# A change to a kernel

A Trainium2 kernel in raw Bass. Each change is traced through the code before it is run; then its result is given, and at the end why.

## The inputs

From the reference program:

~~~python
D_MODEL = 1024
BATCH = 1
SEQ = 256
DEPTH = 2
N_HEADS = 16
HEAD_DIM = D_MODEL // N_HEADS
ATTN_W = N_HEADS * HEAD_DIM
DIL_PAIRS = ((128, 1), (512, 4), (2048, 16))
N_DIL = len(DIL_PAIRS)
BLOCK = 128
KV_RANK = 256
N_IDX_HEADS = 8
IDX_DIM = 64
TOPK_MAX = 256
N_MEM = 256
N_CROSS_HEADS = 4
CROSS_HEAD_DIM = 64
CROSS_WIDTH = N_CROSS_HEADS * CROSS_HEAD_DIM
REL_BUCKETS = 32
REL_MAX_DIST = 2048
D_FF_DENSE = 2816
N_EXPERTS = 8
TOP_K_EXPERTS = 2
D_FF_EXPERT = 3584
RMS_EPS = 1e-6
NEG_INF = -1e30
A_IN = N_DIL * ATTN_W + 2 * ATTN_W + CROSS_WIDTH
B_IN = ATTN_W + KV_RANK + N_IDX_HEADS * IDX_DIM + IDX_DIM + N_IDX_HEADS + CROSS_WIDTH
OUT_IN = ATTN_W + CROSS_WIDTH
N_EVEN = (DEPTH + 1) // 2
N_ODD = DEPTH // 2
kernel_name = "hybrid_dilated_dsa_moe_decoder"
_drawn_inputs = setup_inputs
def setup_inputs(seed: int = 0) -> dict:
    key = jax.random.key(seed)
    ks = iter(jax.random.split(key, 32))
    nrm = lambda shape, fan_in: jax.random.normal(next(ks), shape, jnp.float32) * (fan_in ** -0.5)
    gain = lambda shape: 1.0 + 0.02 * jax.random.normal(next(ks), shape, jnp.float32)
    D = D_MODEL
    return {
        "x": jax.random.normal(next(ks), (BATCH, SEQ, D), jnp.float32),
        "mem": jax.random.normal(next(ks), (BATCH, N_MEM, D), jnp.float32),
        "rel_bias": 0.2 * jax.random.normal(next(ks), (REL_BUCKETS, N_HEADS), jnp.float32),
        "mem_norm": gain((D,)),
        "final_norm": gain((D,)),
        "mixer_norm": gain((DEPTH, D)),
        "ffn_norm": gain((DEPTH, D)),
        "w_mem_kv": nrm((DEPTH, D, 2 * CROSS_WIDTH), D),
        "w_out": nrm((DEPTH, OUT_IN, D), OUT_IN),
        "even_w_in": nrm((N_EVEN, D, A_IN), D),
        "even_w_gate": nrm((N_EVEN, D, D_FF_DENSE), D),
        "even_w_up": nrm((N_EVEN, D, D_FF_DENSE), D),
        "even_w_down": nrm((N_EVEN, D_FF_DENSE, D), D_FF_DENSE),
        "odd_w_in": nrm((N_ODD, D, B_IN), D),
        "odd_kv_norm": gain((N_ODD, KV_RANK)),
        "odd_w_uk": nrm((N_ODD, KV_RANK, N_HEADS, HEAD_DIM), KV_RANK),
        "odd_w_uv": nrm((N_ODD, KV_RANK, N_HEADS, HEAD_DIM), KV_RANK),
        "odd_w_router": nrm((N_ODD, D, N_EXPERTS), D),
        "odd_w_gate": nrm((N_ODD, N_EXPERTS, D, D_FF_EXPERT), D),
        "odd_w_up": nrm((N_ODD, N_EXPERTS, D, D_FF_EXPERT), D),
        "odd_w_down": nrm((N_ODD, N_EXPERTS, D_FF_EXPERT, D), D_FF_EXPERT),
    }
def setup_inputs(seed=0):
    import zlib
    import numpy as np
    out = dict(_drawn_inputs(seed))
    spreads = {}
    factors = {'mem_norm': 4.842, 'final_norm': 2.879, 'odd_kv_norm': 3.261}
    for name, (base, spread) in spreads.items():
        noise = np.random.default_rng([zlib.crc32(name.encode()), seed]).standard_normal(out[name].shape)
        drawn = base * np.exp(spread * noise) if base else spread * noise
        out[name] = __import__('jax').numpy.asarray(drawn.astype(out[name].dtype))
    for name, factor in factors.items():
        out[name] = (out[name] * factor).astype(out[name].dtype)
    return out
~~~

## The kernel

This version passes the check below. Parts that the changes do not touch are left out, as marked.

~~~python
import math
from contextlib import ExitStack
import numpy as np
import concourse.bass as bass
from concourse import mybir
F32 = mybir.dt.float32
F32R = mybir.dt.float32r
I32 = mybir.dt.int32
U32 = mybir.dt.uint32
ALU = mybir.AluOpType
ACT = mybir.ActivationFunctionType
P = 128
D = 1024
DC = D // P
SEQ = 256
TT = SEQ // P
HEADS, HD = 16, 64
PAIRS = HEADS // 2
XPAIRS = 2
NPAIR = PAIRS + XPAIRS
# ... lines 21 to 34 left out
FE = 3584
WIDE = 1024
NT = -(-FE // WIDE)
FTS = [min(WIDE, FE - WIDE * j) for j in range(NT)]
CAP = 128
EXTRA = 2 * SEQ // (CAP + 1)
NPASS = EXPERTS + EXTRA
COLS = NPASS + 1
RING = 7
# ... lines 44 to 50 stand in the diff
C_ID, C_MASK, C_TRI, C_ONES, C_IOTA, C_HOT = 0, 128, 1152, 1280, 1408, 1540
C_TOK, C_ROW = 1536, 1538
C_N = C_HOT + 384
G_MEM, G_MIX0, G_FFN0, G_MIX1, G_FFN1, G_KV, G_N = 0, 8, 16, 24, 32, 40, 42
# ... lines 55 to 93 left out
LAST_TOKENS = last_unit("up", NT - 1)
FFN = [("gate", 0), ("up", 0)]
for _c in range(1, FC):
    FFN += [("gate", _c), ("up", _c), ("down", _c - 1)]
# ... lines 98 to 103 stand in the diff
        last, loaded = [None] * SLOTS, [0] * SLOTS
        def add(key, slot, loads=1):
            self.at[key] = len(self.slot)
            loaded[slot] += loads
            self.previous.append(last[slot])
            self.loads.append(loaded[slot])
            last[slot] = len(self.slot)
            self.slot.append(slot)
        for n in range(8):
            add(("mem", n), (n + 4) % SLOTS)
        for l in range(2):
# ... lines 115 to 124 stand in the diff
                for n in range(8):
                    add(("idx", n), n % SLOTS, 2 if n == IDX_KEY else 1)
        add(("router", 0), SLOTS - 1)
        self.count = len(self.slot)
U = Units()
BASE = U.count
assert all(U.slot[BASE - SLOTS + u] == u for u in range(SLOTS)) and PASS_UNITS % SLOTS == 0
def along(i, first, values):
    if isinstance(i, int):
        return values[i - first]
    step = values[1] - values[0]
    assert all(b - a == step for a, b in zip(values, values[1:]))
    return i * step + (values[0] - first * step)
class Pair:
    def __init__(self, l, idx, par, span=None):
        self.l, self.idx, self.par = l, idx, par
        self.span = [idx] if span is None else list(span)
        self.g = 2 * idx + par
        gs = [2 * i + par for i in self.span]
        self.cross = gs[0] >= PAIRS
        self.nbr = 1 if self.cross or l else NBR
        self.kind = "cross" if self.cross else ("even", "odd")[l]
        self.mats = 1 if self.cross else self.nbr + 2
        self.gs = gs
    def value(self, f):
        return along(self.idx, self.span[0], [f(g) for g in self.gs])
    def unit(self, m):
        return [U.at[("pair", self.l, g, m)] for g in self.gs]
    def before(self):
        full = (NBR + 2, 3)[self.l]
        return self.value(lambda g: full * g if g <= PAIRS else full * PAIRS + g - PAIRS)
    def bank(self, m):
        full = (NBR + 2, 3)[self.l]
        g = self.gs[0]
        return 3 + ((full * g if g <= PAIRS else full * PAIRS + g - PAIRS) + m) % 2
def pair_at(l, g):
    return Pair(l, g // 2, g % 2)
def steps(l, engine, one):
    last = PAIRS // 2 - 3
    span = range(0, last + 1)
    with engine.Fori(0, last + 1) as i:
        for par in range(2):
            now = Pair(l, i, par, span)
            nxt = Pair(l, i + (par + 1) // 2, (par + 1) % 2, [k + (par + 1) // 2 for k in span])
            aft = Pair(l, i + 1, par, [k + 1 for k in span])
            one(now, nxt, aft)
    for g in range(2 * (last + 1), NPAIR):
        one(pair_at(l, g), *(pair_at(l, h) if h < NPAIR else None for h in (g + 1, g + 2)))
def build(nc, x, mem, rel_bias, gains, final_norm, consts, w_mem_kv, w_out, even_w_in, even_w_gate,
# ... lines 174 to 182 left out
    w_o = (rows(w_out[0]), rows(w_out[1]))
# ... lines 184 to 198 left out
    with ExitStack() as ctx:
# ... lines 200 to 203 left out
        ps = ctx.enter_context(nc.psum_tensor("ps", [P, 8, 512], F32))
        big = sb("big", [P, RING * HALF])
# ... lines 206 to 211 left out
        X = sb("X", [P, TT, D])
        XH = sb("XH", [P, TT, D])
# ... lines 214 to 292 left out
        s_raw = [sem(f"raw_in{s}") for s in range(SLOTS)]
        s_hi, s_lo, s_used = map(sem, ("unit_hi", "unit_lo", "unit_used"))
        names = ("evacuated", "turned_v", "values", "scores", "scores_read", "masked", "max", "exp",
                 "added", "summed", "third_left", "third_read", "probs", "probs_turned", "probsT", "mixed", "mix_hi", "mix_lo", "dve_rden")
        s_at = [{n: sem(f"{n}{l}") for n in names} for l in range(2)]
# ... lines 298 to 317 left out
        def views(pair, hh):
            n0 = SEQ if pair.cross else P
# ... lines 320 to 324 left out
        def score_columns(pair, hh, t, b0, b1):
            if pair.nbr == 1:
                n0 = SEQ if pair.cross else P
                src = ps[:, hh, (0, n0)[t]:(n0, n0 + SEQ)[t]]
            elif t == 0:
                src = ps[:, hh, b0 * P:b1 * P]
            elif b1 <= 2:
                src = ps[:, (2, 7)[hh], b0 * SEQ:b1 * SEQ]
            else:
                src = ps[:, pair.bank(pair.nbr), hh * SEQ:(hh + 1) * SEQ]
# ... lines 335 to 342 stand in the diff
            return pr[:, 512 * hh:512 * hh + (512 if pair.cross else CAUSAL)]
        def probs_turned(pair, hh):
            second = selm[:, :] if pair.kind == "even" else zq[:, 0:512]
            return (pts[:, :], second)[hh]
        def norm_bank(c):
            return ps[:, (0, 1, 5, 6)[c % 4], 0:SEQ]
        def mem_bank(l, values):
            return ps[:, ((3, 4), (2, 7))[l][values], :]
# ... lines 351 to 356 left out
        def width(pair, m):
            return RC * P if pair.kind == "odd" and m > 0 else UNIT
        def ring_slot(i):
# ... lines 360 to 369 stand in the diff
        def _(sp):
            def load(i, first, units, src, n=UNIT):
                prev = [U.previous[u] for u in units]
                if prev[0] is not None:
                    sp.wait_ge(s_lo, along(i, first, [p + 1 for p in prev]))
                slot = U.slot[units[0]]
                dst = raw[slot][:, 0:n].rearrange("p (c n) -> p c n", c=src.shape[1])
                sp.dma_start(dst, src).then_inc(s_raw[slot], 16)
            def mat(pair, m):
                l, g = pair.l, pair.g
                if pair.cross:
                    col = (Q_X, O_X)[l] + (g - PAIRS) * P
# ... lines 382 to 385 left out
            def load_pair(pair):
                for m in range(pair.mats):
                    load(pair.idx, pair.span[0], pair.unit(m), mat(pair, m), width(pair, m))
            def stream_loads(l):
                span = range(1, PAIRS // 2)
                load_pair(pair_at(l, 0))
                load_pair(pair_at(l, 1))
# ... lines 393 to 402 stand in the diff
            for t in range(TT):
                sp.dma_start(XH[:, t, :], mem_d[:, t, :]).then_inc(s_mem[t], 16)
            sp.dma_start(ident, consts[:, C_ID:C_ID + P]).then_inc(s_idn, 16)
# ... lines 406 to 412 left out
            def ffn_load(i, first, ns):
                kind, c0 = FFN[ns[0]]
                c = along(i, first, [FFN[n][1] for n in ns])
                src = ffn_w[kind][:, bass.ds(c, 1), :] if kind == "down" else ffn_w[kind][:, :, bass.ds(c * P, P)]
                load(i, first, [U.at[("ffn", n)] for n in ns], src)
# ... lines 418 to 427 left out
            for half in range(2):
                dst = raw[U.slot[u]].rearrange("p (c n) -> p c n", c=DC)[:, :, half * HD:(half + 1) * HD]
                sp.dma_start(dst, w_in[1][:, :, O_KI:O_KI + HD]).then_inc(s_raw[U.slot[u]], 16)
            for n in range(4):
                load(0, 0, [U.at[("idx", IDX_Q + n)]], w_in[1][:, :, O_QI + n * P:O_QI + (n + 1) * P])
            load(0, 0, [U.at[("idx", IDX_W)]], w_in[1][:, :, O_WI:O_WI + IDX_HEADS], NARROW)
            for n in range(2):
                load(0, 0, [U.at[("idx", IDX_C + n)]], w_in[1][:, 4 * n:4 * n + 4, O_C:O_C + RANK])
            stream_loads(1)
            def half_load(i, e):
                kind, j, q = ORDER[2 * i]
                if kind == "down":
                    src = expert_w[kind][:, bass.ds(e * (FE // P) + j * WIDE // P + q, 2), :]
                else:
                    n = HALF // FTS[j]
                    src = expert_w[kind][:, bass.ds(e * DC + q * n // 2, n), j * WIDE:j * WIDE + FTS[j]]
                s = ring_slot(i)
                dst = ring[s].rearrange("p (c n) -> p c n", c=src.shape[1])
                sp.dma_start(dst, src).then_inc(s_ring[s], 16)
            def half_free(i, before):
                sp.wait_ge(s_lo, before + 2 * (i - RING) + 2)
            load(0, 0, [U.at[("router", 0)]], w_router, NARROW)
            sp.wait_ge(s_at[1]["scores_read"], 2 * PAIRS + 1)
# ... lines 451 to 458 left out
            sp.wait_ge(s_at[1]["mixed"], 2 * NPAIR + 1)
# ... lines 460 to 478 left out
        def _(pool):
# ... lines 480 to 484 left out
            src = ebuf.rearrange("h (o j) -> h o j", o=1).broadcast_to([HEADS, COPIES, 384])
            pool.dma_start(scratch.rearrange("p h j -> h p j"), src).then_inc(s_scrw, 16)
# ... lines 487 to 493 left out
            def mask_pair(g, par, first):
                if not first:
                    pool.wait_ge(s_at[0]["probs"], 2 * g - 2)
                for b in range(NBR):
                    m = con[:, C_MASK + b * 256:C_MASK + (b + 1) * 256].rearrange("p (o s) -> p o s", o=1)
                    nc.gpsimd.tensor_tensor(bmp[:, par, :, b, :], bias[:, bass.ds(2 * g, 2), :],
                                            m.broadcast_to([P, 2, 256]), ALU.add).then_inc(s_bm, 1)
            mask_pair(0, 0, True)
            mask_pair(1, 1, True)
            with pool.Fori(1, PAIRS // 2) as i:
                for par in range(2):
                    mask_pair(2 * i + par, par, False)
            def save(rows, tile, count):
# ... lines 507 to 516 left out
            with pool.Fori(0, n_pass) as p:
# ... lines 518 to 520 left out
                pool.indirect_dma_start(sum_rows, bass.IndirectOffsetOnAxis(ap=row_now[:, 0:1], axis=0), ysb, None,
                                        compute_op=ALU.add).then_inc(s_put, 16)
# ... lines 523 to 529 left out
        def _(pe):
            mm, tr = nc.tensor.matmul, nc.tensor.transpose
            def mm3(dst, a, b, start, stop, **kw):
                mm(dst, a[0], b[0], start=start, stop=False, **kw)
                mm(dst, a[0], b[1], start=False, stop=False, **kw)
                return mm(dst, a[1], b[0], start=False, stop=stop, **kw)
            def split(i, first, units, c, n=UNIT):
                pe.wait_ge(s_lo, along(i, first, [u + 1 for u in units]))
# ... lines 538 to 554 left out
            def product(dst, w, src, kc, norm=None):
                for c in range(kc):
                    if norm is not None:
                        pe.wait_ge(s_nlo, DC * norm + c + 1)
                    last = mm3(dst, part(w, A_, c, A_), part(src, A_, c, A_), c == 0, c == kc - 1)
                last.then_inc(s_used, 1)
            def project(pair, m, norm=None):
                S = s_at[pair.l]
# ... lines 563 to 575 stand in the diff
                for t in range(TT):
                    last = tr(value_bank(pair)[:, tok(t)], vT[:, tok(t)], ident)
                last.then_inc(S["turned_v"], 1)
            def keys(pair):
                return kx[:, pair.l * XPAIRS + pair.gs[0] - PAIRS, :] if pair.cross else kT[:, pair.par, :]
            def scores(pair):
                S = s_at[pair.l]
                pe.wait_ge(S["evacuated"], pair.before() + (1 if pair.cross else pair.nbr + 1))
                pe.wait_ge(S["scores_read"], 2 * pair.g + 1)
                k = keys(pair)
                if pair.nbr == 1:
                    turns = [[(0, 0), (1, 0)]] * 2
                else:
                    turns = [[(1, 2), (0, 0), (0, 1), (0, 2), (1, 0), (1, 1)], [(1, 0), (0, 0), (0, 1), (0, 2), (1, 1), (1, 2)]]
                for i in range(len(turns[0])):
                    for hh in range(2):
                        t, b = turns[hh][i]
                        r = slice(HD * hh, HD * hh + HD)
                        if (hh, b) == (1, 2) and t:
                            pe.wait_ge(S["third_left"], pair.g + 1)
                        last = mm(score_columns(pair, hh, t, b, b + 1)[:, 0, :], qT[r, pair.par, b, tok(t)],
                                  k[r, 0:SEQ if pair.cross or t else P], start=True, stop=True)
                        if (hh, b) == (0, 2) and t:
                            last.then_inc(S["third_left"], 1)
                        if i == len(turns[0]) - 1:
                            last.then_inc(S["scores"], 1)
# ... lines 602 to 608 stand in the diff
                    last = tr(turned(pair, hh)[:, tok(b)], probs(pair, hh)[:, tok(a)], ident)
                last.then_inc(S["probs_turned"], 1)
            def mix(pair):
                S = s_at[pair.l]
                pe.wait_ge(S["probsT"], 2 * pair.g + 3)
                pe.wait_ge(S["mix_lo"], pair.g + 1)
                if not pair.cross:
                    pe.wait_ge(S["values"], pair.g + 1)
                v = (vx[:, pair.l * XPAIRS + pair.gs[0] - PAIRS, :, :] if pair.cross else vN[:, :, :])
                for t in range(TT):
                    for hh in range(2):
                        h = slice(HD * hh, HD * hh + HD)
                        n0 = 0 if pair.cross else P * t
                        last = mm(ps[h, 6, n0:SEQ], v[:, t, h], probs_turned(pair, hh)[:, SEQ * t:SEQ * (t + 1) - n0],
                                  start=(t == 0), stop=(t == TT - 1))
                        if t == TT - 1:
# ... lines 625 to 631 stand in the diff
                    for hf in range(2):
                        last = mm3(out_banks(t)[:, hf, :], part(MS, A_, ch, tok(t)),
                                   part(w, A_, 0, slice(hf * 512, (hf + 1) * 512)), ch == 0, ch == NPAIR - 1,
                                   skip_group_check=True)
                    if ch == NPAIR - 1 and t == 0:
                        last.then_inc(s_row0, 1)
                last.then_inc(s_used, 1)
            def step(now, nxt, aft):
# ... lines 640 to 649 stand in the diff
                p(1)
# ... lines 651 to 658 stand in the diff
                pe.sem_inc(s_at[l]["mixed"], 1)
                pe.sem_inc(s_at[l]["probs_turned"], 1)
                first = pair_at(l, 0)
                for m in range(first.mats):
                    project(first, m, norm if m == 0 else None)
                    if m == 0 and behind_queries is not None:
                        behind_queries()
                if l == 0:
# ... lines 667 to 673 stand in the diff
            pe.wait_ge(s_idn, 16)
            norm_turn(NORM_MEM)
            for n in range(8):
                l, q = n // 4, n % 4
# ... lines 678 to 680 left out
                for k in range(2):
# ... lines 682 to 684 left out
                    for j in range(XPAIRS):
                        mm3(mem_bank(l, 0)[:, j * SEQ:(j + 1) * SEQ], part(w, A_, k, tok(j)), part(MS, A_, c, A_),
                            c == 0 and j == 0, c == DC - 1, skip_group_check=True)
                    for t in range(TT):
                        last = mm3(mem_bank(l, 1)[:, t * SEQ:(t + 1) * SEQ], part(MS, A_, c, tok(t)),
                                   part(w, A_, k, slice(XPAIRS * P, 2 * XPAIRS * P)),
# ... lines 691 to 697 left out
            def ffn_unit(i, first, ns, start=False, stop=False, norm=None):
                kind, c0 = FFN[ns[0]]
                c = along(i, first, [FFN[n][1] for n in ns])
                w = split(i, first, [U.at[("ffn", n)] for n in ns], 1 if kind == "down" else DC)
# ... lines 702 to 714 left out
                product(ps[:, (4 if kind == "gate" else 6) + par, 0:SEQ], w, HS, DC, norm)
            ffn_unit(0, 0, [0], norm=NORM_FFN0)
# ... lines 717 to 727 left out
            product(ps[:, 2, 0:SEQ], w, HS, DC, NORM_MIX1)
            def narrow(u, sb_count):
                product(ps[0:8, 7, 0:SEQ], split(0, 0, [u], DC, NARROW), HS, DC, NORM_FFN1 if sb_count == 2 else None)
# ... lines 731 to 735 left out
            for j in range(4):
                w = split(0, 0, [U.at[("idx", IDX_Q + j)]], DC)
                product(ps[:, 3 + j // 2, (j % 2) * SEQ:(j % 2 + 1) * SEQ], w, HS, DC)
# ... lines 739 to 808 left out
            def expert_unit(u, p):
                kind, j, q = ORDER[u]
                pe.wait_ge(s_lo, PASS_UNITS * p + BASE + u + 1)
                slot = u % SLOTS
# ... lines 813 to 861 left out
        def _(act):
            A = nc.scalar.activation
            def hi(i, first, units, n=UNIT):
                slot = U.slot[units[0]]
                act.wait_ge(s_raw[slot], along(i, first, [16 * U.loads[u] for u in units]))
                prev = [U.previous[u] for u in units]
                if prev[0] is not None:
# ... lines 869 to 875 stand in the diff
                if k == NORM_MEM:
                    act.wait_ge(s_one, 1)
                    A(small[:, 56:57], small[:, 57:58], ACT.Sqrt)
                elif k == NORM_MIX0:
# ... lines 880 to 885 left out
                for t in range(TT):
# ... lines 887 to 890 left out
                    last = A((z, pr)[t][:, 0:D], src[:, t, :], ACT.Square, accum_out=ss[:, t:t + 1])
# ... lines 892 to 894 left out
            def norm_hi(k):
                act.wait_ge(s_gns, 16)
                dst = m_hi if k == NORM_MEM else h_hi
                for c in range(DC):
                    act.wait_ge(s_ntr, DC * k + c + 1)
                    A(dst[:, c, :], norm_bank(c), ACT.Copy,
                      scale=gn[:, GCOL[k] + c:GCOL[k] + c + 1]).then_inc(s_nhi, 1)
            def evac(pair, m):
                S = s_at[pair.l]
                if pair is None or m >= pair.mats:
                    return
                act.wait_ge(s_used, along(pair.idx, pair.span[0], [u + 1 for u in pair.unit(m)]))
                if not (isinstance(pair.g, int) and pair.g < 2):
                    act.wait_ge(S["mixed"], 2 * pair.g - 1)
# ... lines 909 to 915 stand in the diff
                if pair.kind == "even" and hh:
                    act.wait_ge(S["summed"], 2 * pair.g + 1)
                zv, pv, n0 = views(pair, hh)
# ... lines 919 to 921 left out
            def probsT(pair, hh):
                S = s_at[pair.l]
                act.wait_ge(S["probs_turned"], 2 * pair.g + hh + 2)
                act.wait_ge(S["mixed"], 2 * pair.g + 1)
                n = 512 if pair.cross else CAUSAL
                nc.scalar.copy(probs_turned(pair, hh)[:, 0:n], turned(pair, hh)[:, 0:n]).then_inc(S["probsT"], 1)
            def step(now, nxt, aft):
                S = s_at[now.l]
                def e(m):
                    if nxt is not None and m < nxt.mats:
                        evac(nxt, m)
                def values():
                    if not now.cross:
                        act.wait_ge(S["turned_v"], now.g + 1)
# ... lines 936 to 963 stand in the diff
                    hi_mat(aft, 1)
                    hi_mat(aft, 2)
                    outs(hi, now, 2)
                act.wait_ge(S["mixed"], 2 * now.g + 3)
                nc.scalar.copy(m_hi[:, bass.ds(now.g, 1), :].rearrange("p o n -> p (o n)"), ps[:, 6, 0:SEQ]).then_inc(S["mix_hi"], 1)
                outs(hi, now, 3)
            def stream(l, done):
                act.sem_inc(s_at[l]["probsT"], 1)
                a, b = pair_at(l, 0), pair_at(l, 1)
                for m in range(done, a.mats):
                    hi_mat(a, m)
                for m in range(a.mats):
                    evac(a, m)
                    hi_mat(b, m)
# ... lines 978 to 980 left out
            nc.scalar.copy(ebuf, ps[0:HEADS, 2, 0:384]).then_inc(s_eb, 1)
            hi(0, 0, [U.at[("mem", 0)]])
            norm_hi(NORM_MEM)
            def mem_out(l):
                act.wait_ge(s_used, U.at[("mem", 4 * l + 3)] + 1)
                two = slice(XPAIRS * l, XPAIRS * (l + 1))
                nc.scalar.copy(kx[:, two, :].rearrange("p j n -> p (j n)"), mem_bank(l, 0)).then_inc(s_me, 1)
                nc.scalar.copy(vx[:, two, :, :], mem_bank(l, 1).rearrange("p (t j n) -> p j t n", t=TT, j=XPAIRS)).then_inc(s_me, 1)
            for n in range(1, 4):
                hi(0, 0, [U.at[("mem", n)]])
            norm_stats(NORM_MIX0)
            for n in range(4, SLOTS):
                hi(0, 0, [U.at[("mem", n)]])
            mem_out(0)
            norm_hi(NORM_MIX0)
            for n in range(SLOTS, 8):
                hi(0, 0, [U.at[("mem", n)]])
            for m in range(3):
                hi_mat(pair_at(0, 0), m)
# ... lines 1000 to 1003 left out
            for n in range(4, SLOTS):
                hi(0, 0, [U.at[("ffn", n)]])
            norm_hi(NORM_FFN0)
            def silu(i, first, ns):
# ... lines 1008 to 1010 left out
                c = along(i, first, [FFN[n][1] for n in ns])
                act.wait_ge(s_used, along(i, first, [U.at[("ffn", n)] + 1 for n in ns]))
# ... lines 1013 to 1015 left out
            def after_unit(n):
                return U.at[("ffn", n)] + SLOTS
            for n in range(8):
                silu(0, 0, [n])
                hi(0, 0, [after_unit(n)])
            span = range(1, FFN_LOOPS - 1)
            with act.Fori(1, FFN_LOOPS - 1) as i:
                for k in range(6):
                    ns = [2 + 6 * b + k for b in span]
                    silu(i, 1, ns)
                    hi(i, 1, [after_unit(n) for n in ns])
            for n in range(2 + 6 * (FFN_LOOPS - 1), len(FFN)):
                silu(0, 0, [n])
                if n < len(FFN) - 1:
                    hi(0, 0, [after_unit(n)])
            norm_stats(NORM_MIX1)
            hi(0, 0, [U.at[("idx", IDX_W)]], NARROW)
            norm_hi(NORM_MIX1)
            for n in range(SLOTS, 8):
                hi(0, 0, [U.at[("idx", n)]])
            def narrow_out(u, count):
                act.wait_ge(s_used, u + 1)
                nc.scalar.copy(nar, ps[0:8, 7, 0:SEQ]).then_inc(s_nar, 1)
            act.wait_ge(s_used, U.at[("idx", IDX_KEY)] + 1)
            nc.scalar.copy(kiT[:, :], ps[:, 2, 0:SEQ])
            for j in range(2):
                act.wait_ge(s_used, U.at[("idx", IDX_Q + 2 * j + 1)] + 1)
                nc.scalar.copy(qiT[:, 2 * j:2 * j + 2, :].rearrange("p a n -> p (a n)"), ps[:, 3 + j, :]).then_inc(s_qie, 1)
# ... lines 1044 to 1049 left out
            hi_mat(pair_at(1, 0), 0)
# ... lines 1051 to 1054 left out
            hi_mat(pair_at(1, 0), 1)
            hi_mat(pair_at(1, 0), 2)
# ... lines 1057 to 1062 left out
            hi(0, 0, [U.at[("router", 0)]], NARROW)
# ... lines 1064 to 1066 left out
            def expert_hi(u, p, before=None):
                i, slot = u // 2, u % SLOTS
                s = ring_slot(i)
                act.wait_ge(s_ring[s], 16 * (HALVES // RING * p + i // RING + 1))
                act.wait_ge(s_used, PASS_UNITS * p + BASE + u - SLOTS + 1)
                nc.scalar.copy(w_hi[:, slot, :], ring[s][:, (u % 2) * UNIT:(u % 2 + 1) * UNIT]).then_inc(s_hi, 1)
# ... lines 1073 to 1083 left out
            def hidden_hi(j, p):
                act.wait_ge(s_ht, NT * p + j + 1)
                n = FTS[j]
                nc.scalar.copy(e_hi[:, j % 2, :, :].rearrange("p k n -> p (k n)")[:, 0:n],
# ... lines 1088 to 1096 left out
            with act.Fori(0, n_pass) as p:
                for u in range(PASS_UNITS):
                    v = u - SLOTS
# ... lines 1100 to 1116 left out
        def _(dve):
            V = nc.vector
            def rest(dst, src, lead):
                return V.tensor_tensor(dst, src, lead.bitcast(F32), ALU.subtract)
            def lo(i, first, units, n=UNIT):
                slot = U.slot[units[0]]
# ... lines 1123 to 1129 stand in the diff
                                              op0=ALU.mult, op1=ALU.subtract)
            def norm_rows(k):
                src = XH if k == NORM_MEM else X
                dve.wait_ge(s_ss, k + 1)
                V.tensor_scalar(ms, ss, 1.0 / D, EPS, ALU.mult, ALU.add).then_inc(s_ms, 1)
# ... lines 1135 to 1139 left out
                for t in range(TT):
                    V.tensor_scalar(XH[:, t, :], src[:, t, :], rstd[:, t:t + 1], None, ALU.mult).then_inc(s_xh, 1)
# ... lines 1142 to 1147 left out
            def read_scores(pair, hh, t, b0, b1):
                zv, pv, n0 = views(pair, hh)
                dst = zv[:, b0:b1, (0, n0)[t]:(n0, n0 + SEQ)[t]]
                src = score_columns(pair, hh, t, b0, b1)
                if pair.cross:
                    return V.tensor_scalar(dst, src, SCALE, None, ALU.mult)
                cols = slice(P, SEQ) if t == 0 else slice(0, SEQ)
                add = bmp[:, pair.par, hh, b0:b1, cols] if pair.l == 0 else bias[:, bass.ds(2 * pair.g + hh, 1), cols]
                return V.scalar_tensor_tensor(out=dst, in0=src, scalar=SCALE, in1=add, op0=ALU.mult, op1=ALU.add)
            def head_scores(pair):
                S = s_at[pair.l]
                if pair.kind == "even":
                    dve.wait_ge(s_bm, NBR * pair.g + NBR)
                    dve.wait_ge(S["scores"], 2 * pair.g + 2)
                    read_scores(pair, 0, 1, 2, 3)
                    read_scores(pair, 1, 1, 2, 3).then_inc(S["third_read"], 1)
                for hh in range(2):
                    n = 2 * pair.g + hh
                    zv, pv, n0 = views(pair, hh)
                    dve.wait_ge(S["scores"], n + 1)
                    read_scores(pair, hh, 0, 0, pair.nbr)
                    read_scores(pair, hh, 1, 0, min(pair.nbr, 2)).then_inc(S["scores_read"], 1)
                    dve.wait_ge(S["scores_read"], n + 2)
                    if pair.kind == "odd":
                        V.tensor_tensor(zv[:, 0, :], zv[:, 0, :], selm[:, :], ALU.add).then_inc(S["masked"], 1)
# ... lines 1173 to 1176 left out
            def head_probs(pair, hh):
                S = s_at[pair.l]
# ... lines 1179 to 1182 left out
                src = pv[:, 0, :]
                if pair.nbr == NBR:
                    if hh:
                        dve.wait_ge(S["probs"], n)
                    V.tensor_tensor(tmp[:, :], pv[:, 0, :], pv[:, 1, :], ALU.add).then_inc(S["added"], 1)
                    dve.wait_ge(S["added"], n + 1)
                    V.tensor_tensor(tmp[:, :], tmp[:, :], pv[:, 2, :], ALU.add).then_inc(S["summed"], 1)
                    dve.wait_ge(S["summed"], n + 1)
                    src = tmp[:, :]
                dve.wait_ge(S["dve_rden"], n + 1)
                if pair.kind == "even" and not hh:
                    dve.wait_ge(S["probs_turned"], n + 1)
                for t, (a, b) in enumerate(((0, n0), (n0, n0 + SEQ))):
                    last = V.tensor_scalar(probs(pair, hh)[:, a:b], src[:, a:b], rden[:, hh, t:t + 1], None, ALU.mult)
                last.then_inc(S["probs"], 1)
# ... lines 1198 to 1209 stand in the diff
                    lo_mat(aft, 0)
                    outs(lo, now, 1)
                    lo_mat(aft, 1)
                    lo_mat(aft, 2)
                    outs(lo, now, 2)
# ... lines 1215 to 1221 stand in the diff
                outs(lo, now, 3)
            def stream(l):
                dve.sem_inc(s_at[l]["scores_read"], 1)
                dve.sem_inc(s_at[l]["mix_lo"], 1)
                if l == 1:
                    choose_keys()
                else:
                    for m in range(pair_at(l, 0).mats):
                        lo_mat(pair_at(l, 0), m)
                for m in range(pair_at(l, 1).mats):
                    lo_mat(pair_at(l, 1), m)
                head_scores(pair_at(l, 0))
                steps(l, dve, step)
            def residual(n, need, banks):
                for t in range(TT):
# ... lines 1237 to 1241 left out
                    V.tensor_tensor(Xt, Xt, banks(t), ALU.add).then_inc(s_xr, 1)
            V.memset(small[:, 57:58], 1.0).then_inc(s_one, 1)
            norm_rows(NORM_MEM)
            lo(0, 0, [U.at[("mem", 0)]])
            norm_lo(NORM_MEM)
            for n in range(1, 4):
                lo(0, 0, [U.at[("mem", n)]])
            norm_rows(NORM_MIX0)
            for n in range(4, SLOTS):
                lo(0, 0, [U.at[("mem", n)]])
            norm_lo(NORM_MIX0)
            for n in range(SLOTS, 8):
                lo(0, 0, [U.at[("mem", n)]])
            stream(0)
            residual(1, U.at[("out", 0, NPAIR - 1)] + 1, out_banks)
            norm_rows(NORM_FFN0)
            for n in range(4, SLOTS):
                lo(0, 0, [U.at[("ffn", n)]])
            norm_lo(NORM_FFN0)
            def hidden(i, first, ns):
# ... lines 1262 to 1265 left out
                c = along(i, first, [FFN[n][1] for n in ns])
                dve.wait_ge(s_fs, c + 1)
                dve.wait_ge(s_used, along(i, first, [U.at[("ffn", n)] + 1 for n in ns]))
# ... lines 1269 to 1273 left out
            def after_unit(n):
                return U.at[("ffn", n)] + SLOTS
            for n in range(8):
                hidden(0, 0, [n])
                lo(0, 0, [after_unit(n)])
            span = range(1, FFN_LOOPS - 1)
            with dve.Fori(1, FFN_LOOPS - 1) as i:
                for k in range(6):
                    ns = [2 + 6 * b + k for b in span]
                    hidden(i, 1, ns)
                    lo(i, 1, [after_unit(n) for n in ns])
            for n in range(2 + 6 * (FFN_LOOPS - 1), len(FFN)):
                hidden(0, 0, [n])
                if n < len(FFN) - 1:
                    lo(0, 0, [after_unit(n)])
            residual(2, U.at[("ffn", len(FFN) - 1)] + 1, lambda t: ps[:, 2 * t:2 * t + 2, :])
            norm_rows(NORM_MIX1)
            lo(0, 0, [U.at[("idx", IDX_W)]], NARROW)
            norm_lo(NORM_MIX1)
            for n in range(SLOTS, 8):
                lo(0, 0, [U.at[("idx", n)]])
# ... lines 1295 to 1311 left out
            def meanwhile(k):
                if k == 2:
                    lo_mat(pair_at(1, 0), 0)
                if k == 4:
                    dve.wait_ge(s_cch, 1)
                    V.tensor_scalar(ms, ss, 1.0 / RANK, EPS, ALU.mult, ALU.add).then_inc(s_cch, 1)
# ... lines 1318 to 1332 left out
            def choose_keys():
# ... lines 1334 to 1336 left out
                V.tensor_tensor(scr[:, 1, P:CAUSAL], scr[:, 0, P:CAUSAL], causal, ALU.add).then_inc(s_tk, 1)
# ... lines 1338 to 1353 left out
                V.tensor_tensor(selm[:, P:CAUSAL], scr[:, 1 - cur, P:CAUSAL], causal, ALU.add).then_inc(s_sel, 1)
# ... lines 1355 to 1384 left out
            V.tensor_tensor(sel, oh0, oh1, ALU.add).then_inc(s_sl, 1)
# ... lines 1386 to 1460 left out
            def add_rows():
                dve.wait_ge(s_xback, 16)
                for t in range(TT):
                    dve.wait_ge(s_cmb, t + 1)
                    b0 = (6, 4)[t]
                    V.tensor_tensor(X[:, t, :], X[:, t, :], ps[:, b0:b0 + 2, :].rearrange("p k n -> p (k n)"),
                                    ALU.add).then_inc(s_xadd, 1)
# ... lines 1468 to 1526 left out
~~~

## The check

Each version is built for the chip and then run in the instruction-level simulator with its race detector on. The run must end, and the outputs must be finite and agree with the reference within bounds. A version can fail by a data race, a semaphore race, a deadlock, NaN or inf, wrong values, a read of memory that it has not written, or a refusal by the build. The simulator fills memory that was never written with NaN and refuses most reads of bytes that still belong to an earlier tile.

## Change 1, to the kernel above

~~~diff
--- before.py
+++ after.py
@@ -44,7 +44,7 @@
 UNIT = 1024
 HALF = 2 * UNIT
 SLOTS = 6
-OUT_IN_STEP = 5
+LATE = PAIRS - 1
 NARROW = DC * EXPERTS
 COPIES = 32
 CAUSAL = P + SEQ
@@ -98,6 +98,13 @@
 FFN.append(("down", FC - 1))
 FFN_LOOPS = (FC - 2) // 2
 IDX_KEY, IDX_Q, IDX_W, IDX_C = 0, 1, 5, 6
+def late_units(l):
+    keys = [("pair", l, PAIRS, 0), ("out", l, 0), ("out", l, 1), ("pair", l, PAIRS + 1, 0)]
+    return keys + [("out", l, ch) for ch in range(2, NPAIR)]
+LATE_AT = {(0, 6, 0): 1, (0, 6, 1): 1, (0, 6, 2): 1, (0, 6, 3): 1, (0, 6, 4): 1, (0, 7, 0): 1, (0, 7, 1): 1,
+           (0, 8, 0): 1, (0, 8, 1): 1, (0, 8, 2): 1, (0, 9, 0): 1, (0, 9, 1): 1, (0, 9, 3): 4,
+           (1, 6, 0): 2, (1, 6, 3): 1, (1, 7, 0): 1, (1, 7, 1): 2, (1, 8, 0): 1, (1, 8, 1): 1, (1, 8, 2): 1,
+           (1, 9, 0): 1, (1, 9, 1): 1, (1, 9, 2): 1}
 class Units:
     def __init__(self):
         self.slot, self.previous, self.loads, self.at = [], [], [], {}
@@ -115,10 +122,11 @@
             for g in range(PAIRS):
                 for m in range((NBR + 2, 3)[l]):
                     add(("pair", l, g, m), m if l == 0 else 3 * (g % 2) + m)
-            for j in range(XPAIRS):
-                add(("pair", l, PAIRS + j, 0), (5, 0)[j] if l == 0 else (0, 5)[j])
-            for ch in range(NPAIR):
-                add(("out", l, ch), (ch + 1) % SLOTS)
+            for key in late_units(l):
+                if key[0] == "pair":
+                    add(key, (5, 0)[key[2] - PAIRS] if l == 0 else (0, 5)[key[2] - PAIRS])
+                else:
+                    add(key, (key[2] + 1) % SLOTS)
             if l == 0:
                 for n in range(len(FFN)):
                     add(("ffn", n), n % SLOTS)
@@ -335,8 +343,12 @@
             return src.rearrange("p (b s) -> p b s", b=b1 - b0)
         def value_bank(pair):
             return ps[:, 5 if pair.l == 0 else 2, 0:SEQ]
+        def one_bank(pair):
+            return pair.kind == "even" or pair.gs[-1] >= LATE
         def turned(pair, hh):
-            return ps[:, 5 if hh == 0 or pair.kind == "even" else 0 if pair.gs[-1] == NPAIR - 1 else 7, :]
+            return ps[:, 5 if hh == 0 or one_bank(pair) else 7, :]
+        def product_bank(pair, m):
+            return ps[:, 6 if pair.cross else pair.bank(m), 0:SEQ]
         def probs(pair, hh):
             if pair.kind == "even":
                 return (pn[:, 0:CAUSAL], pr[:, 0:CAUSAL])[hh]
@@ -360,10 +372,9 @@
             return (i + 3) % RING
         def outs(split_unit, now, place):
             if isinstance(now.g, int):
-                nexts = [("out", now.l, ch) for ch in range(NPAIR)] + [("ffn", n) for n in range(4 if now.l == 0 else 0)]
-                first, count = {(7, 3): (0, 3), (8, 1): (3, 1), (8, 3): (4, 1), (9, 0): (5, 1), (9, 1): (6, 1),
-                                (9, 2): (7, 1), (9, 3): (8, 2 + 4 * (now.l == 0))}.get((now.g, place), (0, 0))
-                for key in nexts[first:first + count]:
+                keys = late_units(now.l) + [("ffn", n) for n in range(4 if now.l == 0 else 0)]
+                first = sum(n for (l, g, k), n in LATE_AT.items() if l == now.l and (g, k) < (now.g, place))
+                for key in keys[first:first + LATE_AT.get((now.l, now.g, place), 0)]:
                     split_unit(0, 0, [U.at[key]])
         block = ctx.enter_context(nc.Block())
         @block.sync
@@ -393,10 +404,11 @@
                 with sp.Fori(1, PAIRS // 2) as i:
                     for par in range(2):
                         load_pair(Pair(l, i, par, span))
-                for g in range(PAIRS, NPAIR):
-                    load_pair(pair_at(l, g))
-                for ch in range(NPAIR):
-                    load(0, 0, [U.at[("out", l, ch)]], w_o[l][:, ch:ch + 1, :])
+                for key in late_units(l):
+                    if key[0] == "pair":
+                        load_pair(pair_at(l, key[2]))
+                    else:
+                        load(0, 0, [U.at[key]], w_o[l][:, key[2]:key[2] + 1, :])
             def mem_load(n):
                 l, q = n // 4, n % 4
                 load(0, 0, [U.at[("mem", n)]], w_kv[l][:, 2 * q:2 * q + 2, :])
@@ -563,13 +575,15 @@
                 n = pair.before() + m
                 if not (isinstance(n, int) and n < 2):
                     pe.wait_ge(S["evacuated"], n - 1)
-                if pair.l == 0 and m == 0 and norm is None:
-                    pe.wait_ge(S["third_read"], PAIRS if pair.cross else pair.g)
+                if pair.cross:
+                    pe.wait_ge(S["mix_lo"], pair.g)
+                elif pair.l == 0 and m == 0 and norm is None:
+                    pe.wait_ge(S["third_read"], pair.g)
                 src, kc = (CS, RC) if pair.kind == "odd" and m > 0 else (HS, DC)
                 if src is CS:
                     pe.wait_ge(s_clo, RC)
                 w = split(pair.idx, pair.span[0], pair.unit(m), kc, width(pair, m))
-                product(ps[:, pair.bank(m), 0:SEQ], w, src, kc, norm)
+                product(product_bank(pair, m), w, src, kc, norm)
             def turn_values(pair):
                 S = s_at[pair.l]
                 pe.wait_ge(S["evacuated"], pair.before() + pair.mats)
@@ -602,7 +616,7 @@
             def turn_probs(pair, hh):
                 S = s_at[pair.l]
                 pe.wait_ge(S["probs"], 2 * pair.g + hh + 1)
-                pe.wait_ge(S["probsT"], 2 * pair.g + 1 + (hh if pair.kind == "even" else 0))
+                pe.wait_ge(S["probsT"], 2 * pair.g + 1 + (hh if one_bank(pair) else 0))
                 if pair.kind == "even" and not hh:
                     pe.wait_ge(S["values"], pair.g + 1)
                 for a, b in ([(0, 0), (1, 2), (2, 1), (3, 3)] if pair.cross else [(0, 0), (1, 1), (2, 2)]):
@@ -625,7 +639,12 @@
                             last.then_inc(S["mixed"], 1)
             def out_unit(l, ch):
                 if ch == 0:
-                    pe.wait_ge(s_at[l]["evacuated"], pair_at(l, NPAIR - 1).before() + 1)
+                    pe.wait_ge(s_at[l]["evacuated"], pair_at(l, PAIRS).before())
+                    pe.wait_ge(s_at[l]["scores_read"], 2 * PAIRS + 1)
+                    if l == 0:
+                        pe.wait_ge(s_at[l]["third_read"], PAIRS)
+                    else:
+                        pe.wait_ge(s_at[l]["values"], PAIRS)
                 pe.wait_ge(s_at[l]["mix_lo"], ch + 2)
                 w = split(0, 0, [U.at[("out", l, ch)]], 1)
                 for t in range(TT):
@@ -640,10 +659,24 @@
                 l = now.l
                 def p(*ms):
                     for m in ms:
-                        if nxt is None:
-                            out_unit(l, m)
-                        elif m < nxt.mats:
+                        if m < nxt.mats:
                             project(nxt, m)
+                if isinstance(now.g, int) and now.g >= LATE:
+                    ahead = {LATE: (0, 1), LATE + 1: (2, 3), LATE + 2: (4, 5, 6)}[now.g]
+                    if nxt is not None:
+                        project(nxt, 0)
+                    if not now.cross:
+                        turn_values(now)
+                    out_unit(l, ahead[0])
+                    turn_probs(now, 0)
+                    out_unit(l, ahead[1])
+                    turn_probs(now, 1)
+                    for ch in ahead[2:]:
+                        out_unit(l, ch)
+                    if nxt is not None:
+                        scores(nxt)
+                    mix(now)
+                    return
                 p(0)
                 if not now.cross:
                     turn_values(now)
@@ -651,8 +684,7 @@
                 turn_probs(now, 0)
                 p(2, 3)
                 turn_probs(now, 1)
-                if nxt is not None:
-                    scores(nxt)
+                scores(nxt)
                 p(4)
                 mix(now)
             def stream(l, norm=None, behind_queries=None):
@@ -667,7 +699,7 @@
                     pe.wait_ge(s_me, 2 * 2)
                 scores(first)
                 steps(l, pe, step)
-                for ch in range(OUT_IN_STEP, NPAIR):
+                for ch in range(LATE, NPAIR):
                     out_unit(l, ch)
             pe.wait_ge(s_rel, 32)
             mm(ps[0:HEADS, 2, 0:384], relb[:, :], con[0:BUCKETS, C_HOT:C_HOT + 384], start=True, stop=True).then_inc(s_e, 1)
@@ -869,7 +901,7 @@
                     act.wait_ge(s_used, along(i, first, [p + 1 for p in prev]))
                 nc.scalar.copy(w_hi[:, slot, 0:n], raw[slot][:, 0:n]).then_inc(s_hi, 1)
             def hi_mat(pair, m):
-                if pair is not None and m < pair.mats:
+                if pair is not None and not pair.cross and m < pair.mats:
                     hi(pair.idx, pair.span[0], pair.unit(m), width(pair, m))
             def norm_stats(k):
                 src = XH if k == NORM_MEM else X
@@ -909,7 +941,7 @@
                 if not pair.cross and m == pair.nbr + 1 and not (isinstance(pair.g, int) and pair.g < 1):
                     act.wait_ge(S["turned_v"], pair.g)
                 dst = qT[:, pair.par, m, :] if m < pair.nbr else kT[:, pair.par, :] if m == pair.nbr else vT[:, :]
-                nc.scalar.copy(dst, ps[:, pair.bank(m), 0:SEQ]).then_inc(S["evacuated"], 1)
+                nc.scalar.copy(dst, product_bank(pair, m)).then_inc(S["evacuated"], 1)
             def exps(pair, hh):
                 S = s_at[pair.l]
                 act.wait_ge(S["max"], 2 * pair.g + hh + 1)
@@ -936,28 +968,31 @@
                         nc.scalar.copy(vN[:, :, :].rearrange("p t n -> p (t n)"), value_bank(now)).then_inc(S["values"], 1)
                 exps(now, 0)
                 if now.kind == "even":
+                    def h(m):
+                        hi_mat(aft, m)
+                        outs(hi, now, m)
                     e(0)
                     values()
-                    hi_mat(aft, 0)
+                    h(0)
                     e(1)
                     exps(now, 1)
-                    hi_mat(aft, 1)
+                    h(1)
                     probsT(now, 0)
                     e(2)
-                    hi_mat(aft, 2)
+                    h(2)
                     e(3)
                     probsT(now, 1)
-                    hi_mat(aft, 3)
+                    h(3)
                     e(4)
-                    hi_mat(aft, 4)
+                    h(4)
                 else:
                     exps(now, 1)
                     e(0)
                     values()
+                    probsT(now, 0)
+                    e(1)
+                    hi_mat(aft, 0)
                     outs(hi, now, 0)
-                    probsT(now, 0)
-                    hi_mat(aft, 0)
-                    e(1)
                     e(2)
                     probsT(now, 1)
                     outs(hi, now, 1)
@@ -1123,7 +1158,7 @@
                 dve.wait_ge(s_hi, along(i, first, [u + 1 for u in units]))
                 rest(w_lo[:, slot, 0:n], raw[slot][:, 0:n], w_hi[:, slot, 0:n]).then_inc(s_lo, 1)
             def lo_mat(pair, m):
-                if pair is not None and m < pair.mats:
+                if pair is not None and not pair.cross and m < pair.mats:
                     lo(pair.idx, pair.span[0], pair.unit(m), width(pair, m))
             def rest_scaled(dst, src, gain, lead):
                 return V.scalar_tensor_tensor(out=dst, in0=src, scalar=gain, in1=lead.bitcast(F32),
@@ -1198,12 +1233,15 @@
             def step(now, nxt, aft):
                 S = s_at[now.l]
                 head_probs(now, 0)
+                def low(m):
+                    lo_mat(aft, m)
+                    outs(lo, now, m)
                 if now.kind == "even":
-                    lo_mat(aft, 0)
-                    lo_mat(aft, 1)
+                    low(0)
+                    low(1)
                     head_probs(now, 1)
-                    lo_mat(aft, 2)
-                    lo_mat(aft, 3)
+                    low(2)
+                    low(3)
                 else:
                     head_probs(now, 1)
                     outs(lo, now, 0)
@@ -1215,7 +1253,7 @@
                 if nxt is not None:
                     head_scores(nxt)
                 if now.kind == "even":
-                    lo_mat(aft, 4)
+                    low(4)
                 dve.wait_ge(S["mix_hi"], now.g + 1)
                 rest(m_lo[:, bass.ds(now.g, 1), :].rearrange("p o n -> p (o n)"), ps[:, 6, 0:SEQ],
                      m_hi[:, bass.ds(now.g, 1), :].rearrange("p o n -> p (o n)")).then_inc(S["mix_lo"], 1)
~~~

### Trace

1. The hunks in order.
 - Constants: `OUT_IN_STEP` goes, `LATE = PAIRS - 1` = 7.
 - `late_units` and `LATE_AT`: new order of late units and the places where they are split.
 - `Units`: late units are added in that order; slots by the same formulas.
 - `one_bank`, `turned`, `product_bank`: bank 5 for both heads of late pairs, bank 6 for cross queries.
 - `outs`: reads `LATE_AT`. `stream_loads`: loads in the new order.
 - `project`: cross waits `mix_lo`; writes `product_bank`.
 - `turn_probs`: the `probsT` wait uses `one_bank`.
 - `out_unit`: new waits at ch 0. PE `step`: late branch. PE `stream`: tail from 7.
 - ACT and DVE: `hi_mat`/`lo_mat` skip cross pairs, `evac` reads `product_bank`, steps call `outs` per m.

2. Unit order. Late keys: x0, o0, o1, x1, o2..o9, which is 12. Slots for l=0: x0 5, o0 1, o1 2, x1 0, o2 3, o3 4, o4 5, o5 0, o6 1, o7 2, o8 3, o9 4. For l=1: x0 0, o0 1, o1 2, x1 5, o2 3, o3 4, o4 5, o5 0, and so on. In l=0, o4 follows x0 in slot 5 and o5 follows x1 in slot 0. In l=1, o4 follows x1 and o5 follows x0. Each is later in the list. The `s_used` counter must therefore rise in list order on PE.

3. PE order in late steps. Step 6 has nxt = pair 7, under the old branch: projects 7's mats. Step 7: `project(nxt, 0)` = x0, `out_unit` 0, then 1. Step 8: x1, o2, o3. Step 9: nxt None, o4, o5, o6. Tail: `range(LATE, NPAIR)` o7, o8, o9. Order x0,o0,o1,x1,o2,o3,o4..o9 equals `late_units`. `s_used` matches.

4. Split order on ACT, l=0. `outs` sums counts of `LATE_AT` with key below (g,place). Counts: step 6: 5; step 7: 2; step 8: 3; step 9: 1+1+4. Total 16 = 12 + 4 ffn. For l=1: step 6: 1 at place 0, 1 at place 3... (1,6,0):2, (1,6,3):1 give 3; step 7: 1+2 = 3; step 8: 3; step 9: 3; total 12. Both match.

5. Is `now.g` an int at step 6? `last = PAIRS//2 - 3` = 1, loop i = 0,1 covers g 0..3; g 4..9 are static. Yes. At step 6, aft = pair 8, cross, so `hi_mat` skips and `outs` supplies. At step 5, aft = pair 7, with five mats; `outs` has none. So list order holds: pair 7's units then late ones.

6. Split waits on `s_used` of the previous user, l=0. Step 6 splits x0 (slot 5), o0 (1), o1 (2), x1 (0), o2 (3). Even pairs use slots m = 0..4; pair 7's mats have been split in step 5 and are consumed in PE step 6. x0's previous in slot 5: mem unit with (n+4)%6=5, n=1 or 7; 7+4=11%6=5. Used long ago. o0, slot 1: pair 7 m=1, projected by PE in step 6 `p(1)` at or near the start. ACT step 6 even order: e(0), values, h(0) [x0], e(1), exps, h(1) [o0]. e(1) already waits for that use. h(2) = o1 after e(2), prev pair 7 m 2, fine. h(3) = x1, slot 0, prev m 0, fine. h(4) = o2, slot 3, prev m 3, after e(4). Closed.

7. Step 7, kind even (g<8): h(0) = o3, slot 4, previous pair 7 m 4, used at PE step 6 `p(4)`. h(1) = o4, slot 5, previous x0, used at PE step 7's start: that requires `mix_lo` ≥ 8, DVE's step 6 end, with +1 seed; 7 steps 0..6 plus 1 = 8. DVE finishes step 6 without needing ACT step 7's later work. ACT step 7 begins with `exps(now,0)`, e(0), waiting `s_used` for x0, so h(1) is safe. DVE step 6's end waits `mix_hi` 7 from ACT's step 6 tail, before. No cycle.

8. x0 in bank 6: PE writes after `mix_lo` ≥ 8, meaning DVE read bank 6 for pair 6; ACT's `mix_hi` read came before that, since DVE waits `mix_hi`. ACT evac x0 waits `s_used`, then reads bank 6. Then `mix(pair 7)` writes bank 6; does PE wait for the evac? `scores(nxt)` waits `evacuated` ≥ before(8)+1 and comes before mix on PE. Closed. For step 9, nxt None, no bank 6 product. For x1 at step 8, `mix_lo` ≥ 9, the same pattern.

9. Evac waits. e(0) for x0: `mixed` ≥ 2*8-1 = 15; seed 1 plus 2 per pair: after pair 6, 15. Met. It guards qT parity: qT[par 0] read by scores(6), earlier. x1: `mixed` ≥ 17 after pair 7. ACT in step 8 is after that wait. In step 7 nothing else evacuates. `evacuated` on PE for project x0: n = 40, wait 39; x1: n = 41, wait 40. Fine for l=1: before(8)=24.

10. Banks for `out_unit`. The `out_banks(t)` definition is in left-out lines. The ch 0 waits cover `evacuated` before(8) (banks 3, 4 via `pair.bank`), `scores_read` 17 (scores of pair 7 read from banks 0,1), `third_read` 8 (2, 7) for l=0, `values` 8 for l=1 (bank 2). Hence candidates are among 0,1,2,3,4,7. But cross scores write ps[:, hh, ...] i.e. banks 0, 1 in full (n0 = 256, two tokens of 256 = 512), and `scores(8)` follows o0, o1. Accumulators spanning 10 units must therefore avoid 0, 1, 5, 6, leaving 2, 3, 4, 7: four banks, exactly two tokens by two halves. The old code scored the cross pairs before its first out unit at step 9, and 2,3,4,7 is consistent with that. Why, then, the `scores_read` wait: for the l=0 t=1 columns and for l=1 nothing further; harmless if reachable.

11. Who else touches 2,3,4,7 after o0? l=0 pair 7's third-branch: t=1, b=2 goes to `pair.bank(3)` = bank 3 or 4, hh columns. Read by `third_read`? In `head_scores`, `read_scores(pair,0,1,2,3)` and hh 1, then `third_read` inc. `third_read` ≥ 8 means pairs 0..7. Even t=1 b<2 goes to banks 2 and 7, read before `scores_read`: per pair 2 incs, seed 1, so 17 = pairs 0..7 complete. Closed; that is why it is there. Value bank l=0 is 5.

12. Bank 5 in step 7, l=0. `turn_values(7)` writes bank 5; needs earlier `probsT` of pair 6's second half evacuated. `mix(6)` waited `probsT` 15 on PE. ACT reads values, incs `values`; `turn_probs(7,0)` waits `values` 8 for even. For l=1, value bank 2, and `turn_values(7)` comes before `out_unit(1,0)`, which waits `values` ≥ 8 (pair 7's is the eighth). ACT's `values()` needs e(0) first in odd: x0 `s_used`, issued by PE before. Good.

13. l=1, `turn_probs(7,1)` now bank 5 too: `probsT` ≥ 2*7+1+1 = 16, seed 1 plus 14 plus head 0's = 16. ACT `probsT(now,0)` waits `probs_turned` ≥ 16: seed 1 + 14 + 1. ACT must reach it: odd order exps both, e(0), values, probsT0. PE between turn0 and turn1 issues o1, which needs its split. In step 7 l=1, units split: step 6 place 0: x0, o0; place 3: o1. Before step 7, all done. o1 `mix_lo` ≥ 3. Fine. Step 8 needs x1, o2 before turn0, o3 before turn1. Split: step 7 place 0: x1, place 1: o2, o3. Ready. Step 9: o4 before turn0, o5 before turn1: step 8 places 0,1,2: o4, o5, o6. All earlier.

14. l=1 split slot waits. Odd pairs use 3*(g%2)+m: pair 6 slots 0,1,2, pair 7 slots 3,4,5. Step 6 place 0: x0 slot 0 (pair 6 m0, used in PE step 5), o0 slot 1, both fine. Place 3: o1 slot 2, pair 6 m2, used. Could be earlier; fine. Step 7 place 0: x1 slot 5, previous pair 7 m2, used step 6. Place 1: o2 slot 3, o3 slot 4. Fine. Step 8 place 0: o4 slot 5, previous x1, used at PE step 8 start; ACT e(0) waited. Place 1: o5 slot 0, prev x0. Place 2: o6 slot 1, prev o0. Step 9: o7 (slot 2, o1), o8 (3, o2), o9 (4, o3): `mix_lo` needs only ≥ 5. Fine.

15. l=0 step 8 (cross, odd branch): places 0,1,2: o5 (slot 0, x1 used), o6 (slot 1, o0), o7 (slot 2, o1). `LATE_AT` puts o8 and o9 at step 9 places 0, 1 and ffn 0..3 at place 3, whose previous users are o5..o8. Does ffn 3 waiting for o8 in the PE tail close a cycle? o8 waits `mix_lo` ≥ 10, met after DVE step 8, and its own split is earlier. No cycle.

16. DVE order. Step 6: low(4) = o2 follows `head_scores(7)`; PE needs o2 only in step 8. Step 7: `low(1)` = o4 precedes `head_probs(now, 1)`; its hi half follows ACT `exps(now, 1)`, which needs `summed` from head 0 only. No cycle. In the odd branch ACT issues `hi_mat(aft, 0)` before `outs(0)` and DVE the reverse, but both are non-empty in no step.

17. SP order. Each load waits `s_lo` of its slot's previous unit: o3 slot 4 waits pair 7 m 4, split in DVE step 5; o4 waits x0. All precede. The assert on `BASE - SLOTS`: o5..o9, router have slots 0,1,2,3,4,5. It holds.

18. Bank 7 in l=1: pair 6's second turned probabilities sit there; `mix(6)` waited `probsT` ≥ 15, so ACT's copy is done before o0. Bank 6 start flags: the product stops its group before `mix` opens with `start=(t == 0)`. The Trainium skill's PSUM page says `first_mm` clears the bits of the written quadrants of a bank, so the two head groups on partitions 0-63 and 64-127 stay separate.

19. Weighing. No fault found. The riskiest access is the cross query product in bank 6, shared with `mix`, ACT's and DVE's reads; `pe.wait_ge(S["mix_lo"], pair.g)` closes the entry and the `evacuated` wait in `scores(nxt)` closes the exit. The unseen `out_banks` definition is the remaining uncertainty. The forecast is a pass.

Verdict before the run: it passes the check (chance of passing: 88 in 100).

### Result

The version failed with a data race.

~~~text
RaceCondition: Single-core race (core 0)
READ(big) without proper synchronization with prior op WRITE(big) that updates raw_in0 to 176, but this READ only waited on raw_in0 >= 160. The prior op is SDMA packets on HWDGE queue of SP (qSPDynamicHW) engines 0,1,2,3,4,5,6,7,8,9,10,11,12,13,14,15 (#60 on engine 0).
Prior Instruction I-195 :  SP DMACopy wait:S[unit_lo]>=52 out=[dt.float32@big_set:[[14336, 128], [1, 1024]]] in=[dt.float32@in_w_out_set+655360:[[1024, 128], [1, 1024]]] queue=qSPDynamicHW mode=Copy oob_is_err=True cce_op=AluOpType.bypass single_packet=False ant_dge_precooked=True  update:S[raw_in0]+=16
Current Instruction I-6132 : ACT TensorCopy wait:S[unit_used]>=44 out=[dt.float32r@w_hi_set:[[6144, 128], [1, 1024]]] in=[dt.float32@big_set:[[14336, 128], [1, 1024]]]  update:S[unit_hi]++1
~~~

## Trying a fix

I-195 loads `("out", 0, 5)`, row 640 of `w_out`, into slot 0 as its eleventh load (176), once `unit_lo` is 52: x1, unit 51, is split. I-6132 splits that same x1: tenth load (160), `unit_used` 44 for pair 7's mat 0. It is a second split. In an even step `h(3)` now calls `outs(hi, now, 3)`, and the unchanged line that ends ACT's `step` calls it again; with `(0, 6, 3): 1` both pick x1. The first split releases the load, which nothing orders before the second read. DVE's `low(3)` and closing `outs(lo, now, 3)` repeat likewise. Each place must run once. Guarding both closing calls supplies that and keeps `LATE_AT`; the odd and cross branches, without a place 3 of their own, still need the calls.

~~~diff
--- before.py
+++ after.py
@@ -1002,5 +1002,6 @@
                 act.wait_ge(S["mixed"], 2 * now.g + 3)
                 nc.scalar.copy(m_hi[:, bass.ds(now.g, 1), :].rearrange("p o n -> p (o n)"), ps[:, 6, 0:SEQ]).then_inc(S["mix_hi"], 1)
-                outs(hi, now, 3)
+                if now.kind != "even":
+                    outs(hi, now, 3)
             def stream(l, done):
                 act.sem_inc(s_at[l]["probsT"], 1)
@@ -1258,5 +1259,6 @@
                 rest(m_lo[:, bass.ds(now.g, 1), :].rearrange("p o n -> p (o n)"), ps[:, 6, 0:SEQ],
                      m_hi[:, bass.ds(now.g, 1), :].rearrange("p o n -> p (o n)")).then_inc(S["mix_lo"], 1)
-                outs(lo, now, 3)
+                if now.kind != "even":
+                    outs(lo, now, 3)
             def stream(l):
                 dve.sem_inc(s_at[l]["scores_read"], 1)
~~~

Layer 0's late splits then number 5, 2, 3 and 6, which is the 12 late units and four FFN units, each once on both engines, so `unit_hi` and `unit_lo` match the list again. Layer 1 was never doubled, since its step 6 is odd. The guard adds no wait. What the first fault may have hidden is a bank clash, as `out_banks` is not printed, or a clash with the expert ring's early loads; the printed waits close the likely banks 2, 3, 4 and 7. Chance of passing: 86 in 100.

The patched version passed the check.

The run confirms the cause: with each closing call kept out of even steps, the race is gone and nothing else shows, though the patched version was not run on a chip. The patch cures the fault. It takes away only the duplicate split and adds no wait, so it gives up no part of the change. ACT and DVE were patched together, and neither guard was tested alone. `out_banks` stayed a guess.

## Why change 1 failed

`outs` keeps no cursor: what it splits follows from the step and the place alone, so a place that holds a unit may be visited only once in a step. Before the change, an even step reached `outs` only in its closing line, and that protected place 3.

A chip could be harmed. The Trainium skill's DMA page lets a load's full semaphore say that its data has landed, but nothing holds that load back from a later read of the old bytes. The second copy can put chunk 5's bytes, or a mixture, into slot 0 of `w_hi` before PE projects pair 9. The extra increments also leave `unit_hi` and `unit_lo` one ahead of the list. The harm on a chip was not run.

The trace in hindsight. Step 4 went wrong: "Total 16 = 12 + 4 ffn", "Both match." It summed the table's entries and assumed that each place is called once in a step. Step 6 listed h(0) to h(4) but left out the closing `outs` call, and step 16, on the DVE order, left out DVE's. Step 10 also named banks 2 and 7 for `third_read`. By `score_columns` that wait covers the third block in `pair.bank(3)`, bank 3 or 4, and `scores_read` covers banks 2 and 7 in layer 0, as step 11 then has it. That slip has no part in the race.

Adding up what every call splits, instead of the entries, gives 6 splits in kernel step 6 and 17 in layer 0, against 16 keys. Step 17 checked the loads only against the intended splits, so the load of chunk 5 was never set against a later read of slot 0. The patched version brings the splits back to the 16 that step 4 counted.

To carry over. When a schedule table is looked up by step and place and the change adds calls, list every call site that runs in one step, shared tails included. Add up the units that each of those calls hands out and compare the sum with the number of units in the list, because a table total alone does not show a place visited twice.
